# A change to a kernel

A Trainium2 kernel in Tile. Each change is traced through the code before it is run; then its result is given, and at the end why.

## The inputs

From the reference program:

~~~python
D_MODEL = 1024
BATCH = 1
SEQ = 512
DEPTH = 1
MIX_WIDTH = D_MODEL
HEAD_DIM = 64
ATTN_WIDTH = MIX_WIDTH // 2
N_Q_HEADS = ATTN_WIDTH // HEAD_DIM
N_KV_HEADS = 2
KV_GROUP = N_Q_HEADS // N_KV_HEADS
KV_WIDTH = N_KV_HEADS * HEAD_DIM
WINDOW = 128
ATTN_BLOCK = 128
LRU_WIDTH = MIX_WIDTH - ATTN_WIDTH
LRU_BLOCKS = 8
LRU_BLOCK_W = LRU_WIDTH // LRU_BLOCKS
CONV_WIDTH = 4
LRU_C = 8.0
IN_SPLITS = [ATTN_WIDTH, ATTN_WIDTH + KV_WIDTH, ATTN_WIDTH + 2 * KV_WIDTH, ATTN_WIDTH + 2 * KV_WIDTH + LRU_WIDTH]
IN_COLS = ATTN_WIDTH + 2 * KV_WIDTH + 2 * LRU_WIDTH
N_EXPERTS = 32
TOP_K = 4
D_EXPERT = D_MODEL
SWIGLU_LIMIT = 7.0
SWIGLU_ALPHA = 1.702
MOE_BLOCK = 256
EPS = 1e-6
kernel_name = "hymba_griffin_swa_sink_moe_adaln"
_drawn_inputs = setup_inputs
def setup_inputs(seed: int = 0) -> dict:
    key = jax.random.key(seed)
    ks = jax.random.split(key, 26)
    L, D, E, F = DEPTH, D_MODEL, N_EXPERTS, D_EXPERT
    nrm = lambda k, shape, s: jax.random.normal(k, shape, jnp.float32) * s
    a0 = jax.random.uniform(ks[13], (L, LRU_WIDTH), jnp.float32, minval=0.9, maxval=0.999)
    root = a0 ** (1.0 / LRU_C)
    return {
        "x": nrm(ks[0], (BATCH, SEQ, D), 1.0),
        "c": nrm(ks[1], (BATCH, D), 1.0),
        "w_ada": nrm(ks[2], (L, D, 6 * D), 0.5 * D ** -0.5),
        "b_ada": nrm(ks[3], (L, 6 * D), 0.02),
        "g_mix": 1.0 + nrm(ks[4], (L, D), 0.05),
        "w_in": nrm(ks[5], (L, D, IN_COLS), D ** -0.5),
        "conv_w": nrm(ks[6], (L, CONV_WIDTH, LRU_WIDTH), CONV_WIDTH ** -0.5),
        "conv_b": nrm(ks[7], (L, LRU_WIDTH), 0.02),
        "w_rg_a": nrm(ks[8], (L, LRU_BLOCKS, LRU_BLOCK_W, LRU_BLOCK_W), LRU_BLOCK_W ** -0.5),
        "b_rg_a": nrm(ks[9], (L, LRU_BLOCKS, LRU_BLOCK_W), 0.02),
        "w_rg_x": nrm(ks[10], (L, LRU_BLOCKS, LRU_BLOCK_W, LRU_BLOCK_W), LRU_BLOCK_W ** -0.5),
        "b_rg_x": nrm(ks[11], (L, LRU_BLOCKS, LRU_BLOCK_W), 0.02),
        "lru_lambda": jnp.log(root) - jnp.log1p(-root),
        "sinks": nrm(ks[12], (L, N_Q_HEADS), 0.5),
        "g_attn_out": 1.0 + nrm(ks[14], (L, ATTN_WIDTH), 0.05),
        "g_lru_out": 1.0 + nrm(ks[15], (L, LRU_WIDTH), 0.05),
        "w_out": nrm(ks[16], (L, MIX_WIDTH, D), MIX_WIDTH ** -0.5),
        "g_ffn": 1.0 + nrm(ks[17], (L, D), 0.05),
        "w_router": nrm(ks[18], (L, D, E), D ** -0.5),
        "b_router": nrm(ks[19], (L, E), 0.01),
        "w_gu": nrm(ks[20], (L, E, D, 2 * F), D ** -0.5),
        "b_gu": nrm(ks[21], (L, E, 2 * F), 0.02),
        "w_down": nrm(ks[22], (L, E, F, D), F ** -0.5),
        "b_down": nrm(ks[23], (L, E, D), 0.02),
        "g_final": 1.0 + nrm(ks[24], (D,), 0.05),
    }
def setup_inputs(seed=0):
    import zlib
    import numpy as np
    out = dict(_drawn_inputs(seed))
    spreads = {}
    factors = {'b_rg_a': 33.232,
     'b_rg_x': 7.266,
     'sinks': 8.0,
     'b_router': 3.459,
     'b_gu': 8.0,
     'b_down': 8.0}
    for name, (base, spread) in spreads.items():
        noise = np.random.default_rng([zlib.crc32(name.encode()), seed]).standard_normal(out[name].shape)
        drawn = base * np.exp(spread * noise) if base else spread * noise
        out[name] = __import__('jax').numpy.asarray(drawn.astype(out[name].dtype))
    for name, factor in factors.items():
        out[name] = (out[name] * factor).astype(out[name].dtype)
    return out
~~~

## The kernel

This version passes the check below. Parts that the changes do not touch are left out, as marked.

~~~python
from contextlib import ExitStack
import concourse.bass as bass
import concourse.tile as tile
from concourse import mybir
from concourse._compat import with_exitstack
FT = mybir.dt.float32
BF = mybir.dt.bfloat16
FR = mybir.dt.float32r
I32 = mybir.dt.int32
U32 = mybir.dt.uint32
AF = mybir.ActivationFunctionType
OP = mybir.AluOpType
# ... lines 13 to 16 left out
S = 512
D = 1024
NT = 4
KD = 8
HD = 64
NE = 32
# ... lines 23 to 25 left out
NSLOT = 21
DEPTH = 4
EARLY = 6
# ... lines 29 to 32 left out
def block_kernel(ctx, tc, x, c, w_ada, b_ada, g_mix, w_in, conv_w, conv_b, w_rg_a, b_rg_a, w_rg_x,
# ... lines 34 to 36 left out
    V, A, PE, G = nc.vector, nc.scalar, nc.tensor, nc.gpsimd
    MS = bass.MemoryType
    keep = ctx.enter_context(tc.tile_pool(name="keep", bufs=1))
    wk = ctx.enter_context(tc.tile_pool(name="work", bufs=1))
    ring = ctx.enter_context(tc.tile_pool(name="ring", bufs=1))
    dram = ctx.enter_context(tc.tile_pool(name="dram", bufs=1, space=MS.DRAM))
    h2_d = dram.tile([S, D], FT, name="h2_d")
    x1_d = dram.tile([S * 4, 256], FT, name="x1_d")
    mod_d = dram.tile([2, 2 * D], FT, name="mod_d")
    ctx.enter_context(tc.manual_schedule())
    psp = ctx.enter_context(tc.tile_pool(name="psum", bufs=1, space=MS.PSUM))
    pall = psp.tile([128, 8, 512], FT, name="pall")
    turn = {"b": 0, "t": 0, "s": 0}
    def bank():
        turn["b"] = (turn["b"] + 1) % 6
        return pall[:, turn["b"], :]
    def tr():
        turn["t"] ^= 1
        return pall[:, 6 + turn["t"], :]
    def slot(i, name="wc"):
        return ring.tile([128, 2048], FT, name=name, tag=f"r{i}")
    class Carve:
        def __init__(self, i):
            self.t, self.o = slot(i, f"small{i}"), 0
        def tile(self, shape, dt, name=None, **kw):
            n = 1
            for d in shape[1:]:
                n *= d
            w = n if dt != BF else n // 2
            v = self.t[:shape[0], self.o:self.o + w]
            self.o += (w + 7) // 8 * 8
            assert self.o <= 2048, name
            v = v if dt == FT else v.bitcast(dt)
            if len(shape) == 3:
                v = v.rearrange("p (a b) -> p a b", a=shape[1])
            if len(shape) == 4:
                v = v.rearrange("p (a b c) -> p a b c", a=shape[1], b=shape[2])
            return v
    pa, pb, pc, pm = [Carve(i) for i in (17, 18, 19, 20)]
    a4 = [wk.tile([128, D], FT, name=f"a{i}") for i in range(NA4)]
    a4 += [pc.tile([128, D], FT) for i in range(NA4, 7)]
    xg = wk.tile([128, D], FT, name="xg")
    gt1 = wk.tile([128, KD, 128], FT, name="gt1", tag="xT", bufs=1).rearrange("p k n -> p (k n)")
    kT0 = wk.tile([128, 512], FT, name="kT", tag="bg", bufs=1)
    vv = pb.tile([128, 512], FT, name="vv").rearrange("p (t n) -> p t n", t=NT)
    def s2():
        turn["s"] ^= 1
        i = turn["s"]
        return a4[4 + i // 2][:, (i % 2) * 512:(i % 2) * 512 + 512]
# ... lines 86 to 89 left out
    for r0, ap in ((R_C, r128(c)), (R_GMIX, r128(g_mix)), (R_SH, r128(b_ada)[:16])):
        A.dma_start(rows[r0:r0 + ap.shape[0]], ap)
    xs = a4[:4]
    for tb in range(NT):
        nc.sync.dma_start(xs[tb], x[0, tb * 128:(tb + 1) * 128, :])
    def load_ada(g, k, i):
        w = slot(i)
        nc.sync.dma_start(w, w_ada[0, k * 128:(k + 1) * 128, g * 2048:(g + 1) * 2048])
        return w
    def load_cols(i, s):
        w = slot(s).rearrange("p (k n) -> p k n", k=KD)
        nc.sync.dma_start(w, w_in[0, :, i * 256:(i + 1) * 256].rearrange("(k p) n -> p k n", p=128))
        return w
    def load_first(j):
        ws = []
        for h in range(2):
            w = slot(2 + 2 * j + h).rearrange("p (k n) -> p k n", k=KD)
# ... lines 107 to 117 left out
    jp = pb.tile([128, 128], I32, name="jp")
    G.iota(jp, pattern=[[1, 128]], base=0, channel_multiplier=-1)
# ... lines 120 to 122 left out
    G.memset(xg[:, 512:], 0.0)
# ... lines 124 to 126 left out
    wr = pb.tile([128, KD, NE], FT, name="wr")
    brb = pm.tile([128, NE], FT, name="brb")
    btg = keep.tile([128, 768], FT, name="btg")
    def rep_rows(dst, src, off, dims, n=32):
        G.dma_start(dst, bass.AP(tensor=src.tensor, offset=src.offset + off, ap=[[0, n]] + dims))
    for r0, ap in (
# ... lines 133 to 136 left out
        G.dma_start(rows2[r0 - 32:r0 - 32 + ap.shape[0]], ap)
# ... lines 138 to 142 left out
    for nm, src in (("a", w_rg_a), ("x", w_rg_x)):
        G.dma_start(wg[nm], src[0].rearrange("(b two) i j -> (two i) b j", two=2))
# ... lines 145 to 149 left out
    A.activation(xg[:, 0:32], ones, AF.Sqrt)
    cols = pm.tile([128, R_END], FT, name="cols")
    def turn_rows(src, r0, n):
        pt = tr()
        PE.transpose(pt[:, :n], src, ident[:n, :n])
# ... lines 155 to 161 left out
    def rstd_of(dst, ssq, n, w, E=V):
        v = wk.tile([128, w], FT, name="rv", tag=f"rv{w}", bufs=2)
        q = wk.tile([128, w], FT, name="rq", tag=f"rq{w}", bufs=2)
        V.tensor_scalar(v, ssq, 1.0 / n, EPS, op0=OP.mult, op1=OP.add)
        A.activation(q, v, AF.Sqrt)
# ... lines 167 to 170 left out
        E.tensor_mul(dst, q, v)
    ssq = pm.tile([128, NT, 2], FT, name="ssq")
    rs1 = pm.tile([128, NT], FT, name="rs1")
    hts = [slot(i, "hT").rearrange("p (k n) -> p k n", k=4) for i in range(2)]
# ... lines 175 to 177 left out
    def split(h, l, v, E=V):
        A.activation(h, v, AF.Copy)
        E.tensor_tensor(l, v, h, op=OP.subtract)
    def parts(i, sh, sl):
        hi[i], lo[i] = [slot(s, "wp").rearrange("p (k n) -> p k n", k=KD).bitcast(FR) for s in (sh, sl)]
# ... lines 183 to 186 left out
    def split_part(i, k0, k1, E=V):
        split(hi[i][:, k0:k1, :], lo[i][:, k0:k1, :], wi[i][:, k0:k1, :], E)
# ... lines 189 to 194 left out
    def hcol(k, sl=slice(0, S)):
        return hhs[k // 4][:, k % 4, sl], hls[k // 4][:, k % 4, sl]
    mrow0 = [xg[:, i * 256:i * 256 + 256] for i in range(2)]
    mcol0 = pb.tile([128, 2, 2], FT)
    pconv = [pall[:, i, :] for i in range(4)]
    sh1c = pm.tile([128, KD], FT, name="sh1c")
    g1c = pm.tile([128, KD], FT, name="g1c")
# ... lines 202 to 205 left out
    def ada12(g, k0, k1):
        p = tr()
        for k in range(k0, k1):
            for j in range(4):
                PE.matmul(p[32 * j:32 * j + 32], cols[:, R_C + k:R_C + k + 1].to_broadcast([128, 32]),
                          sent[g, k][:, j * 512:j * 512 + 512], start=(k == k0), stop=(k == k1 - 1),
                          tile_position=(0, 32 * j))
        V.tensor_add(mrow[:, g - 1, :], p, mrow[:, g - 1, :])
    def ada0(j):
        p = pall[:, 6 + j % 2, 0:256]
        for k in range(KD):
            for h in range(2):
                g = 2 * h + k % 2
                PE.matmul(p[32 * g:32 * g + 32], cols[:, R_C + k:R_C + k + 1].to_broadcast([128, 32]),
                          wa0[j][h][:, k, :], start=(k < 2), stop=(k >= KD - 2), tile_position=(0, 32 * g))
        A.activation(mrow0[j % 2], p, AF.Copy)
    def scaled(j):
        m = mrow0[j % 2]
        p = pall[:, 6 + j % 2, 256:].rearrange("p (i n) -> p i n", i=2)
# ... lines 225 to 229 left out
        ks = slice(2 * j, 2 * j + 2)
        V.tensor_tensor(sh1c[:, ks], p[:, 0:2], cols[:, R_SH + 2 * j:R_SH + 2 * j + 2], op=OP.add)
        V.tensor_tensor(g1c[:, ks], p[:, 2:4], cols[:, R_SC + 2 * j:R_SC + 2 * j + 2], op=OP.add)
        V.tensor_mul(g1c[:, ks], g1c[:, ks], cols[:, R_GMIX + 2 * j:R_GMIX + 2 * j + 2])
        for k in (2 * j, 2 * j + 1):
            h = hhs[k // 4][:, k % 4, :]
            A.activation(h, hT(k), AF.Identity, scale=g1c[:, k:k + 1], bias=sh1c[:, k:k + 1])
            V.tensor_scalar(hT(k), hT(k), g1c[:, k:k + 1], sh1c[:, k:k + 1], op0=OP.mult, op1=OP.add)
            V.tensor_tensor(hls[k // 4][:, k % 4, :], hT(k), h, op=OP.subtract)
    def recurrent(j, bs):
        for b in bs:
            for k in (2 * j, 2 * j + 1):
                mm3(pconv[b], *wcol(3 + b // 2, k, b % 2 * 128), *hcol(k), k == 0, k == KD - 1)
    pk = pall[:, 4, :]
    pv = pall[:, 5, :]
    def keys_values(j):
        for k in (2 * j, 2 * j + 1):
            mm3(pk, *wcol(2, k, 0), *hcol(k), k == 0, k == KD - 1)
            mm3(pv, *wcol(2, k, 128), *hcol(k), k == 0, k == KD - 1)
    def log_decay():
        V.tensor_scalar(t0, lam, -1.0, None, op0=OP.mult)
        V.tensor_tensor(t0, t0, lam, op=OP.min)
        A.activation(t0, t0, AF.Exp)
# ... lines 253 to 265 left out
    def transposed(dst, src, second=None, nxt=tr):
        for q in range(2):
            p = nxt().rearrange("p (k n) -> p k n", k=4)
            for i in range(4):
                k = 4 * q + i
                PE.transpose(p[:, i, :], src[:, k * 128:(k + 1) * 128], ident)
            if q and second:
                second.tensor_copy(dst(q), p)
            else:
                A.activation(dst(q), p, AF.Copy)
    def halves(q, sh, sl):
        hhs[q], hls[q] = [slot(s, "hp").rearrange("p (k n) -> p k n", k=4).bitcast(FR) for s in (sh, sl)]
    xn = a4[4:7] + [gt1]
    for t0_, t1_ in ((0, 1), (1, 2), (2, 4)):
        for tb in range(t0_, t1_):
            A.activation(xn[tb], xs[tb], AF.Square, accum_out=ssq[:, tb, 0:1])
# ... lines 282 to 284 left out
    for tb in range(NT):
        ts = slice(tb * 128, tb * 128 + 128)
        transposed(lambda q: hts[q][:, :, ts], xn[tb], V, lambda q=[]: q.append(0) or pall[:, (2 * tb + len(q) + 5) % 8, :])
# ... lines 288 to 325 left out
    ident4 = pm.tile([128, NE], FT, name="ident4")
    V.tensor_reduce(ident4, ident.rearrange("p (g e) -> p e g", g=4), axis=AX.X, op=OP.add)
    iota_e = pm.tile([128, NE], FT, name="iota_e")
    G.iota(iota_e, pattern=[[1, NE]], base=0, channel_multiplier=0, allow_small_or_imprecise_dtypes=True)
    tri = pm.tile([128, 128], BF, name="tri")
    V.tensor_scalar(tri, jp, 0, None, op0=OP.is_gt)
    oneb = pm.tile([128, 128], BF, name="oneb")
    V.memset(oneb, 1.0)
    posm = keep.tile([128, NT, NE], FT, name="posm")
    vals = keep.tile([128, NT, NE, 5], BF, name="vals")
    cnt = keep.tile([1, NE], I32, name="cnt")
    slots = keep.tile([128, 256], BF, name="slots")
    G.iota(slots, pattern=[[1, 256]], base=1, channel_multiplier=0,
           allow_small_or_imprecise_dtypes=True)
    rep = keep.tile([128, 128], BF, name="rep")
    repi = a4[4][:, :512].rearrange("p (t n) -> p t n", t=4)
    tmask = keep.tile([128, 4], FT, name="tmask")
    G.iota(repi, pattern=[[32, 4], [0, 4], [1, 32]], base=0, channel_multiplier=-1,
           allow_small_or_imprecise_dtypes=True)
    V.tensor_scalar(repi, repi, 0.0, None, op0=OP.is_equal)
    V.tensor_reduce(tmask, repi[:, :, :32], axis=AX.X, op=OP.add)
    reps = a4[4][:, 512:640]
# ... lines 348 to 353 left out
    G.iota(pcol, pattern=[[0, 1]], base=0, channel_multiplier=4, allow_small_or_imprecise_dtypes=True)
    V.tensor_copy(vals[:, :, :, 0], pcol[:, :, None].to_broadcast([128, NT, NE]))
# ... lines 356 to 374 left out
    G.dma_start(brb, bcast_rows(b_router, NE))
    for j in range(4):
        G.dma_start(btg[32 * j:32 * j + 32, :512].rearrange("e (two n) -> e two n", two=2),
                    b_gu[0].rearrange("e (two j n) -> e two j n", two=2, j=4)[:, :, j, :])
        G.dma_start(btg[32 * j:32 * j + 32, 512:], b_down[0, :, j * 256:(j + 1) * 256])
    for k in range(4, KD):
        send(1, k)
    def proj(col, p=None):
        p = bank() if p is None else p
        for k in range(KD):
            mm3(p, *wcol(col // 256, k, col % 256), *hcol(k), k == 0, k == KD - 1)
        return p
    def t8(i, name):
        return slot(i, name).rearrange("p (b n) -> p b n", b=4)
    xc, va, vi = t8(14, "xc"), t8(6, "va"), t8(7, "vi")
    def conv(b):
# ... lines 391 to 393 left out
        for j in range(3):
            V.scalar_tensor_tensor(xc[:, b, 3 - j:], p[:, :S - 3 + j], cw(j), xc[:, b, 3 - j:],
                                   op0=OP.mult, op1=OP.add)
    def gates(b):
# ... lines 398 to 404 left out
        A.activation(va[:, b, :], pr, AF.Sigmoid, bias=cols[:, R_BA + b:R_BA + b + 1])
        A.activation(vi[:, b, :], pi, AF.Sigmoid, bias=cols[:, R_BX + b:R_BX + b + 1])
# ... lines 407 to 409 left out
    for i in range(4):
        A.activation(kT[i // 2][i % 2 * HD:i % 2 * HD + HD], pk[i // 2 * HD:i // 2 * HD + HD], AF.Copy)
    vT = a4[5][:, :512]
    A.activation(vT, pv, AF.Copy)
# ... lines 414 to 423 left out
    def qproj(m):
        p = proj(m * 128)
        A.activation(qT[:, m, :], p, AF.Copy)
# ... lines 427 to 430 left out
    A.activation(vv, pt, AF.Copy)
# ... lines 432 to 440 left out
    for k in range(6, KD):
        send(2, k)
    for b in range(4):
        A.activation(hl[:, b, :], va[:, b, :], AF.Tanh, scale=ncoef[:, b:b + 1])
        V.tensor_scalar(hl[:, b, :], hl[:, b, :], 0.0, None, op0=OP.max)
    for b in range(4):
        A.activation(hl[:, b, :], hl[:, b, :], AF.Sqrt)
        V.tensor_mul(vi[:, b, :], vi[:, b, :], hl[:, b, :])
    def lru(b):
        A.activation(va[:, b, :], va[:, b, :], AF.Exp, scale=coef[:, b:b + 1])
# ... lines 451 to 458 left out
    g2c, sh2c = [keep.tile([128, KD], FT, name=n) for n in ("g2c", "sh2c")]
    gt2 = keep.tile([128, 256], FT, name="gt2")
    wr2 = pm.tile([128, KD, NE], FT, name="wr2")
# ... lines 462 to 466 left out
    def scores(qb):
        tsl = slice(qb * 128, (qb + 1) * 128)
        k0 = max(qb - 1, 0)
        nk = qb - k0 + 1
        off = 2 - nk
        sc = slot((1, 8)[qb % 2], "sc").rearrange("p (h a n) -> p h a n", h=8, a=2)
        pq = [pall[:, i, :].rearrange("p (i a n) -> p i a n", i=2, a=2) for i in range(4)]
        for g in range(4):
            if g % 2 == 0:
                yield
            for i in range(2):
                sl = slice(i * HD, (i + 1) * HD)
                PE.matmul(pq[g // 2 * 2 + i][:, g % 2, off:, :], qT[sl, g, tsl], kT[g // 2][sl, k0 * 128:(qb + 1) * 128],
# ... lines 480 to 482 left out
        for g in range(4):
            V.scalar_tensor_tensor(sc.rearrange("p (c g i) a n -> p c i g a n", c=2, g=2)[:, g // 2, g % 2, :, off:, :],
                                   pq[g][:, :, off:, :], HD ** -0.5,
                                   rel[:, None, off:, :].to_broadcast([128, 2, nk, 128]),
# ... lines 487 to 493 left out
    def softmax(qb):
        sc, st, off = SC[qb]
        for h in range(8):
            A.activation(sc[:, h, off:, :], sc[:, h, off:, :], AF.Exp, bias=st[:, 0, h:h + 1],
                         accum_out=st[:, 2, h:h + 1])
        A.activation(st[:, 1, :], st[:, 1, :], AF.Exp)
    def probs(qb):
# ... lines 501 to 503 left out
        V.tensor_tensor(sc[:, 0:4, off:, :], sc[:, 0:4, off:, :],
                        st[:, 3, 0:4, None, None].to_broadcast([128, 4, 2 - off, 128]), op=OP.mult)
        for h in range(4, 8):
            G.tensor_scalar(sc[:, h, off:, :], sc[:, h, off:, :], st[:, 3, h:h + 1], 0.0, op0=OP.mult, op1=OP.add)
    def values(qb, fill):
        sc, st, off = SC[qb]
        po_ = pall[:, 5, :]
        pts = {}
        steps = [(c_, a) for c_ in range(2) for a in range(off, 2)]
        for n in range(len(steps) + 1):
            if n < len(steps):
# ... lines 515 to 519 left out
                A.activation(pts[n], pp, AF.Copy)
# ... lines 521 to 528 left out
    def merge(qb, at):
        tsl = slice(qb * 128, (qb + 1) * 128)
        V.tensor_tensor(attnT[:, :, tsl], at, cols[:, R_GA:R_GA + 4, None].to_broadcast([128, 4, 128]),
                        op=OP.mult)
        sq = a4[5][:, 512:].rearrange("p (h n) -> p h n", h=4)
        A.activation(sq, at, AF.Square)
    def merged(qb, E=G):
        tsl = slice(qb * 128, (qb + 1) * 128)
        sq = a4[5][:, 512:].rearrange("p (h n) -> p h n", h=4)
# ... lines 538 to 540 left out
    lsq = a4[6][:, 512:]
    asq = xg[:, 0:512]
    def gelu(b):
# ... lines 544 to 546 left out
        A.activation(t, t, AF.Tanh)
# ... lines 548 to 564 left out
    def router_weights():
        yield
        V.tensor_tensor(wr2, wr, g2c[:, :, None].to_broadcast([128, KD, NE]), op=OP.mult)
        p = tr()
        for k in range(KD):
            if k == 4:
                yield
            PE.matmul(p[:, :NE], sh2c[:, k:k + 1].to_broadcast([128, 128]), wr[:, k, :],
                      start=(k == 0), stop=(k == KD - 1))
        V.tensor_add(brb, p[:, :NE], brb)
        yield
    woh, wol = {}, {}
    def parts_out(i, sh, sl):
        woh[i], wol[i] = [slot(s, "wop").rearrange("p (k n) -> p k n", k=2).bitcast(FR) for s in (sh, sl)]
# ... lines 579 to 584 left out
    def load_out(*which):
        for i in which:
            w = slot((9, 11, 12, 11)[i]).rearrange("p (k n) -> p k n", k=2)
# ... lines 588 to 594 left out
    def gate(m):
        p = pall[:, 4, :]
        for k in range(KD):
            mm3(p, *wcol(5 + m // 2, k, m % 2 * 128), *hcol(k), k == 0, k == KD - 1)
            if k in (1, 3):
                yield
        A.activation(gx, p, AF.Copy)
        A.activation(gts[m % 2], p, AF.Square)
# ... lines 603 to 617 left out
    gx = xg[:, 512:]
    gts = (a4[6][:, :512], a4[5][:, :512])
    def run_all(g):
        for _ in g:
            pass
# ... lines 623 to 627 left out
    run_all(scores(0))
# ... lines 629 to 631 left out
    run_all(scores(1))
# ... lines 633 to 637 left out
    run_all(gate(0))
    def after(qb, at):
        g = gelu(qb)
        softmax(qb + 1)
        next(g)
        merge(qb, at)
        if qb == 1:
            scale_out(1)
        probs(qb + 1)
        run_all(g)
        merged(qb)
    s = skip(scores(2))
    at = values(0, s)
    V.tensor_copy(sh2c, mod_cols(pb, "m2", 1)[1])
    V.tensor_copy(g2c, mod_cols(pb, "m3", 2)[0])
    after(0, at)
    run_all(s)
    run_all(gate(1))
    scale_out(0, G)
    s = skip(scores(3))
    at = values(1, s)
    after(1, at)
    run_all(s)
    parts_out(0, 15, 13)
    split_out(0, 0)
    run_all(gate(2))
# ... lines 664 to 672 left out
    at = values(2, gate_split())
# ... lines 674 to 676 left out
    after(2, at)
    run_all(router_weights())
    load_out(3)
    run_all(g3)
    run_all(gelu(3))
# ... lines 682 to 697 left out
    at = values(3, wout_1())
# ... lines 699 to 703 left out
    for i, sq in enumerate((asq, lsq)):
# ... lines 705 to 711 left out
    lg = pm.tile([128, NT, NE], FT, name="lg")
    tv = pm.tile([128, NT, 8], FT, name="tv")
    tix = pm.tile([128, NT, 8], U32, name="tix")
    sel4 = pm.tile([128, NT, TOPK, NE], FT, name="sel4")
    selb = pm.tile([128, NT, NE], BF, name="selb")
    x1 = xs
    ts_ = slot(8, "ts").rearrange("p (i n) -> p i n", i=4)
    ts_ = [ts_[:, i, :] for i in range(4)]
    turn["t4"] = 0
    h2T = slot(1, "h2T").rearrange("p (b k n) -> p b k n", b=2, k=KD)
    def assemble(tb, i):
        xt = x1[tb]
        for n in range(2):
            nsl = slice(n * 512, (n + 1) * 512)
            V.scalar_tensor_tensor(xt[:, nsl], po[tb, i, n], rsh[:, i, tb:tb + 1], xt[:, nsl],
                                   op0=OP.mult, op1=OP.add)
            if i:
                A.activation(ts_[turn["t4"]], xt[:, nsl], AF.Square, accum_out=ssq[:, tb, n:n + 1])
                turn["t4"] = (turn["t4"] + 1) % 3
    def normed(tb, E=V):
        V.tensor_add(ssq[:, tb, 0:1], ssq[:, tb, 0:1], ssq[:, tb, 1:2])
        rstd_of(rs1[:, tb:tb + 1], ssq[:, tb, 0:1], D, 1, E)
    def scaled_rows(tb):
        h2 = a4[4 + tb % 3]
        A.activation(h2, x1[tb], AF.Copy, scale=rs1[:, tb:tb + 1])
        return h2
    def store(tb):
        G.dma_start(h2_d[tb * 128:(tb + 1) * 128, :], scaled_rows(tb))
    def store_last():
        nc.sync.dma_start(h2_d[384:512, :], h2_last)
        for tb in (2, 3):
            store_x(tb, nc.sync)
    def store_x(tb, E):
        E.dma_start(x1_d.rearrange("(t j) n -> t (j n)", j=4)[tb * 128:(tb + 1) * 128, :], x1[tb])
    def turned(tb):
        xT = h2T[:, tb % 2]
        transposed(lambda q: xT[:, 4 * q:4 * q + 4, :], x1[tb])
    def router(tb):
        xT = h2T[:, tb % 2]
        p = bank() if tb + 1 < NT else pall[:, 3, :]
        for k in range(KD):
            g = k % 4
            PE.matmul(p[32 * g:32 * g + 32, :128], wr2[:, k, :], xT[:, k, :], start=(k < 4), stop=(k >= 4),
                      tile_position=(0, 32 * g))
        lt = ts_[3][:, tb * 128:tb * 128 + 128]
        A.activation(lt, p[:, :128], AF.Copy)
        lgp[tb] = (p[:, 128:128 + NE], lt)
    def summed(tb):
        p, lt = lgp[tb]
        PE.matmul(p, lt, ident4, start=True, stop=True)
        lgp[tb] = p
    lgp = {}
    def choose(tb):
        V.scalar_tensor_tensor(lg[:, tb, :], lgp[tb], rs1[:, tb:tb + 1], brb, op0=OP.mult, op1=OP.add)
        V.max(tv[:, tb, :], lg[:, tb, :])
        V.max_index(tix[:, tb, :], tv[:, tb, :], lg[:, tb, :])
        V.tensor_tensor(sel4[:, tb], iota_e[:, None, :].to_broadcast([128, TOPK, NE]),
                        tix[:, tb, :TOPK, None].to_broadcast([128, TOPK, NE]), op=OP.is_equal)
        V.tensor_reduce(selb[:, tb], sel4[:, tb].rearrange("p k e -> p e k"), axis=AX.X, op=OP.max)
    def place(tb):
        for u in range(tb):
# ... lines 773 to 780 stand in the diff
        return wk.tile(shape, dt, name=name, tag=name, bufs=bufs)
# ... lines 782 to 800 stand in the diff
            wout(3, 0)
    wout(0, 1)
    pp = pall[:, 1, :(NT + 1) * NE].rearrange("p (t e) -> p t e", e=NE)
    pick = xg[:, :512].rearrange("p (t n) -> p t n", t=NT)
    def placed(tb, E=G):
        place(tb)
        V.scalar_tensor_tensor(posm[:, tb], pp[:, tb], 1.0, selb[:, tb], op0=OP.add, op1=OP.mult)
        E.tensor_scalar(pick[:, tb], slots[:, :128], posm[:, tb, 0:1], rs1[:, tb:tb + 1],
                        op0=OP.is_equal, op1=OP.mult)
    def hot(oh, e, c, tb):
        V.tensor_scalar(oh[:, tb], slots, 256.0 * c, posm[:, tb, e:e + 1], op0=OP.add, op1=OP.is_equal)
    def hot_tile(at):
        return at[:, :NT * 128].bitcast(BF).rearrange("p (t n) -> p t n", t=NT)
    px = [pall[:, i, :].rearrange("p (k n) -> p k n", k=4) for i in (4, 2)]
    def picked(tb, *qs):
        for k in [4 * q + i for q in qs or (0, 1) for i in (3, 2, 1, 0)]:
            PE.matmul(px[k // 4][:, k % 4, :], x1[tb][:, k * 128:(k + 1) * 128], pick[:, tb],
                      start=(tb == 0 and k % 4 == 3), stop=(tb == NT - 1 and k % 4 == 0))
    for tb in range(NT - 1):
        wout(tb + 1, 1, (0,))
        if tb:
            router(tb - 1)
        if tb == 2:
            placed(0)
        wout(tb + 1, 1, (1,))
        if tb:
            summed(tb - 1)
        assemble(tb, 1)
        normed(tb)
        if tb == 1:
            choose(0)
        turned(tb)
        if tb < 2:
            store(tb)
            store_x(tb, G)
    router(2)
    assemble(3, 1)
    choose(1)
    picked(0, 1)
    turned(3)
    summed(2)
    placed(1, V)
    normed(3, G)
    picked(0, 0)
    choose(2)
    router(3)
    picked(1, 0)
    summed(3)
    placed(2, V)
    picked(1, 1)
    choose(3)
    h2f = h2T.rearrange("p b k n -> p (b k n)")
    OH = {e: hot_tile(h2f[:, 512 * i:512 * i + 512]) for i, e in enumerate((1, 0, 2))}
    some = [(tb, e) for tb in range(NT) for e in (1, 0, 2)]
# ... lines 855 to 864 left out
    bias(0)
    picked(3)
    V.tensor_copy(cnt, pp[0:1, NT, :])
    hots(8)
    xt_ = new("xT")
    for k in range(KD):
        if k < 4:
            A.activation(xt_[:, k, :], px[k // 4][:, k % 4, :], AF.Identity, scale=g2c[:, k:k + 1], bias=sh2c[:, k:k + 1])
        else:
            V.tensor_scalar(xt_[:, k, :], px[k // 4][:, k % 4, :], g2c[:, k:k + 1], sh2c[:, k:k + 1],
# ... lines 875 to 877 left out
    gsel = pm.tile([128, NT, NE], FT, name="gsel")
    def gates_of():
        V.tensor_tensor(ge, tv[:, :, :TOPK], tv[:, :, 0:1].to_broadcast([128, NT, TOPK]), op=OP.subtract)
        A.activation(ge, ge, AF.Exp)
        V.tensor_reduce(gs, ge, axis=AX.X, op=OP.add)
        V.reciprocal(gs, gs)
        V.tensor_tensor(ge, ge, gs[:, :, None].to_broadcast([128, NT, TOPK]), op=OP.mult)
        V.tensor_tensor(sel4, sel4, ge[:, :, :, None].to_broadcast([128, NT, TOPK, NE]), op=OP.mult)
        V.tensor_reduce(gsel, sel4.rearrange("p t k e -> p t e k"), axis=AX.X, op=OP.add)
        gres = pm.tile([128, NT, NE], FT, name="gres")
        for i in range(3):
            src = gres if i else gsel
            V.tensor_copy(vals[:, :, :, 2 + i], src)
            if i < 2:
                V.tensor_sub(gres, src, vals[:, :, :, 2 + i])
    state = {"i": 0}
    part = lambda i: a4[i].rearrange("p (t n) -> p t n", t=4)
    flat = lambda i: a4[i]
    INFO, XT, GI, XROW = {}, {}, {}, {}
    def prep(e, c, oh, own=None, bk=5, tbs=range(NT)):
        mk = (lambda n: own[n]) if own else new
        for tb in tbs:
            hot(oh, e, c, tb)
        yield
        where(e, c, oh, mk, bk)
        yield
        yield from spots(e, c, mk)
    def spots(e, c, mk):
        p, g1 = INFO[e, c]
        PE.matmul(p[:, 16:56], rep, g1.rearrange("p b t c -> p (b t c)"), start=True, stop=True)
        p2 = p[:, 16:56].rearrange("p (b t c) -> p b t c", b=2, t=4)
        f, si = mk("f"), mk("si")
        V.tensor_copy(f[:, 0], p2[:, :, :, 1])
        V.scalar_tensor_tensor(si, p2[:, :, :, 0], jcol, f[:, 0], op0=OP.add, op1=OP.add)
        V.tensor_copy(f[:, 1], p2[:, :, :, 3])
        V.tensor_tensor(f[:, 1], f[:, 1], p2[:, :, :, 2], op=OP.add)
        V.tensor_tensor(f[:, 1], f[:, 1], p2[:, :, :, 4], op=OP.add)
        INFO[e, c] = (si, f)
        yield
    def where(e, c, oh, mk, bk):
        p = pall[:, bk, 0:56]
        for b in range(2):
            for tb in range(NT):
                PE.matmul(p[:, 5 * b:5 * b + 5], oh[:, tb, 128 * b:128 * b + 128], vals[:, tb, e, :],
                          start=(tb == 0), stop=(tb == NT - 1))
        p3 = p[:, 0:10].rearrange("p (b c) -> p b c", b=2)
        i1 = mk("i1")
        gi = GI[e, c] = mk("gi")
        V.tensor_reduce(i1, p3[:, :, 0:2], axis=AX.X, op=OP.add)
        V.tensor_scalar(gi, i1, 0.25, 1024.0, op0=OP.mult, op1=OP.add)
        g1 = mk("g1")
        V.tensor_tensor(g1, p3[:, :, None, :].to_broadcast([128, 2, 4, 5]),
                        tmask[:, None, :, None].to_broadcast([128, 2, 4, 5]), op=OP.mult)
        INFO[e, c] = (p, g1)
    def gather(e, b, x_, reg=None):
        XROW[e, b] = x_
        def rows(p0, p1):
            G.indirect_dma_start(out=x_[p0:p1], out_offset=None, in_=h2_d,
                                 in_offset=bass.IndirectOffsetOnAxis(
                                     ap=GI[e, b // 2][p0:p1, b % 2:b % 2 + 1], axis=0),
                                 bounds_check=S - 1, oob_is_err=False)
        if reg is None:
            return rows(0, 128)
        with tc.If(reg > 128 * b + 64) as cmp:
            rows(0, 128)
        with cmp.Else():
            with tc.If(reg > 128 * b + 32) as small:
# ... lines 945 to 970 stand in the diff
            nc.sync.dma_start(w.rearrange("p (k n) -> p k n", k=2),
                              w_down[0, e, i * 256:(i + 1) * 256, :].rearrange("(k p) n -> p k n", p=128))
            for h in range(2):
                WD[e].append(w[:, h * D:(h + 1) * D].rearrange("p (j n) -> p j n", j=4))
    pg = lambda b, t: pall[:, 2 + t % 2 if b else t, :]
    pd = lambda t: pall[:, 4 + t % 2, 0:256]
    def xpose(e, b, xT):
        turn_x(e, b, xT)
        scale_x(e, b, xT, 0, 4)
    def scale_x(e, b, xT, k0, k1):
        p = pall[:, 0 if b else 6, :].rearrange("p (k n) -> p k n", k=4)
        for k in range(k0, k1):
            A.activation(xT[:, k, :], p[:, k, :], AF.Identity, scale=g2c[:, k:k + 1], bias=sh2c[:, k:k + 1])
    def turn_x(e, b, xT):
        x_ = XROW[e, b]
        for q in range(2):
            p = pall[:, (0 if b else 6) + q, :].rearrange("p (k n) -> p k n", k=4)
            for i in range(4):
                k = 4 * q + i
                PE.transpose(p[:, i, :], x_[:, k * 128:(k + 1) * 128], ident)
            if q:
                ks = slice(4, 8)
                V.tensor_tensor(xT[:, ks, :], p, g2c[:, ks, None].to_broadcast([128, 4, 128]), op=OP.mult)
# ... lines 994 to 1026 stand in the diff
        A.activation(sg, ga, AF.Sigmoid, scale=1.702)
        V.tensor_scalar(up, up, -7.0, 7.0, op0=OP.max, op1=OP.min)
        V.tensor_tensor(ga, ga, sg, op=OP.mult)
        V.scalar_tensor_tensor(ga, up, 1.0, ga, op0=OP.add, op1=OP.mult)
    def hpose(dst, src, bk, t0, t1, h=0):
        p = pall[:, bk, :].rearrange("p (t c n) -> p t c n", t=2, c=2)[:, h:h + t1 - t0]
        for t in range(t0, t1):
            for c_ in range(2):
                PE.transpose(p[:, t - t0, c_, :], src[:, t, c_ * 128:(c_ + 1) * 128], ident)
        A.activation(dst.rearrange("p t (c n) -> p t c n", c=2)[:, t0:t1], p, AF.Copy)
    def dn(e, ht, t, k0=0, k1=KD):
        w = WD[e]
        h4 = ht.rearrange("p t (c n) -> p t c n", c=2)
        for k in range(k0, k1):
# ... lines 1041 to 1049 stand in the diff
                                  in_=y, in_offset=None, bounds_check=S * 4 - 1, oob_is_err=False,
# ... lines 1051 to 1187 stand in the diff
    for tb in range(NT):
        xo.append(wchunk())
        (nc.sync, A)[tb % 2].dma_start(xo[tb][:, :D], x1_d.rearrange("(t j) n -> t (j n)", j=4)[tb * 128:(tb + 1) * 128, :])
    ss = wk.tile([128, NT], FT, name="ss")
    rs = wk.tile([128, NT], FT, name="rs")
    A.activation(rs, tmask, AF.Sqrt)
    for tb in range(NT):
        A.activation(pall[:, 2 * tb:2 * tb + 2, :].rearrange("p b n -> p (b n)"), xo[tb][:, :D], AF.Square,
                     accum_out=ss[:, tb:tb + 1])
        if tb < 3:
            (V, G, G)[tb].tensor_tensor(xo[tb][:, D:], xo[tb][:, :D], gf[:, :D], op=OP.mult)
        if tb % 2 == 0:
            continue
        rstd_of(rs[:, tb - 1:tb + 1], ss[:, tb - 1:tb + 1], D, 2)
        for u in (tb - 1, tb):
            if u < 3:
                V.tensor_scalar(xo[u][:, D:], xo[u][:, D:], rs[:, u:u + 1], None, op0=OP.mult)
            else:
                V.scalar_tensor_tensor(xo[u][:, D:], xo[u][:, :D], rs[:, u:u + 1], gf[:, :D],
                                       op0=OP.mult, op1=OP.mult)
            nc.sync.dma_start(out[0, u * 128:(u + 1) * 128, :], xo[u][:, D:])
_INS = ['x', 'c', 'w_ada', 'b_ada', 'g_mix', 'w_in', 'conv_w', 'conv_b', 'w_rg_a', 'b_rg_a', 'w_rg_x',
        'b_rg_x', 'lru_lambda', 'sinks', 'g_attn_out', 'g_lru_out', 'w_out', 'g_ffn', 'w_router',
        'b_router', 'w_gu', 'b_gu', 'w_down', 'b_down', 'g_final']
_OUTS = [((1, 512, 1024), 'float32')]
def kernel(**inputs):
    import numpy as _np
    import concourse.bacc as _bacc
    import concourse.tile as _tile
    from concourse import mybir as _mybir
    from concourse.bass_utils import run_bass_kernel_spmd as _run
    nc = _bacc.Bacc("TRN2", target_bir_lowering=False, num_devices=1)
    arrays, args = {}, []
    for name in _INS:
        a = _np.ascontiguousarray(inputs[name])
        arrays[f"in_{name}_dram"] = a
        args.append(nc.dram_tensor(f"in_{name}_dram", a.shape, _mybir.dt.from_np(a.dtype), kind="ExternalInput").ap())
    for i, (shape, dtype) in enumerate(_OUTS):
        dt = _mybir.dt.from_np(_np.dtype(dtype))
        args.append(nc.dram_tensor(f"out_{i}_dram", shape, dt, kind="ExternalOutput").ap())
    with _tile.TileContext(nc) as tc:
        block_kernel(tc, *args)
    r = _run(nc, [arrays], core_ids=[0])
    return r.results[0]["out_0_dram"]
~~~

## The check

Each version is built for the chip and then run in the instruction-level simulator with its race detector on. The run must end, and the outputs must be finite and agree with the reference within bounds. A version can fail by a data race, a semaphore race, a deadlock, NaN or inf, wrong values, a read of memory that it has not written, or a refusal by the build. The simulator fills memory that was never written with NaN and refuses most reads of bytes that still belong to an earlier tile. Tile gives a tile its slot at its first write; tiles of one tag take their slots in the order in which the code first writes them, while other ready work may be reordered; a deadlock over slots is found when the kernel is built.

## Change 1, to the kernel above

~~~diff
--- before.py
+++ after.py
@@ -773,8 +773,8 @@
             PE.matmul(pp[:, tb, :], oneb, selb[:, u, :], start=(u == 0), stop=(u == NT - 1))
         if tb < NT:
             PE.matmul(pp[:, tb, :], tri, selb[:, tb, :], start=(tb == 0), stop=True)
-    KINDS = {"g1": ([128, 2, 4, 5], BF, 4), "i1": ([128, 2], FT, 2), "gi": ([128, 2], I32, 4),
-             "f": ([128, 2, 2, 4], FT, 5), "si": ([128, 2, 4], I32, 5),
+    KINDS = {"g1": ([128, 2, 4, 5], BF, 4), "i1": ([128, 2], FT, 2), "gi": ([128, 2], I32, 5),
+             "f": ([128, 2, 2, 4], FT, 6), "si": ([128, 2, 4], I32, 6),
              "xT": ([128, KD, 128], FT, 1), "bg": ([128, 512], FT, 1)}
     def new(name):
         shape, dt, bufs = KINDS[name]
@@ -782,19 +782,16 @@
     BIAS = {}
     bd_ = wk.tile([128, 256], FT, name="bd")
     BD = [bd_] * NE
-    def spread(e, p, dst, src, copy=True):
+    def spread(e, p, dst, src):
         for j in range(4):
             PE.matmul(p[32 * j:32 * j + 32], ident[:, 32 * j + e:32 * j + e + 1].to_broadcast([128, 32]),
                       src, start=True, stop=True, tile_position=(0, 32 * j))
-        if copy:
-            A.activation(dst, p, AF.Copy)
-    def bias(e, copy=True):
+        A.activation(dst, p, AF.Copy)
+    def bias(e, bk=5):
         BIAS[e] = new("bg")
-        spread(e, pall[:, 5], BIAS[e], btg[:, :512], copy)
-    def bias_copy(e):
-        A.activation(BIAS[e], pall[:, 5], AF.Copy)
+        spread(e, pall[:, bk], BIAS[e], btg[:, :512])
     def bias2(e):
-        spread(e, pall[:, 1, :256], BD[e], btg[:, 512:])
+        spread(e, pall[:, 5, :256], BD[e], btg[:, 512:])
     for tb in range(NT):
         assemble(tb, 0)
         if tb == 0:
@@ -945,26 +942,26 @@
                 rows(0, 64)
             with small.Else():
                 rows(0, 32)
-    ORDER = (17, 14, 7, 12, 18, 11, 15, 13, 10, 9, 6, 2, 3, 4, 5, 16, 0, 8, 1, 19, 20)
+    ORDER = (17, 14, 7, 12, 18, 11, 15, 13, 10, 9, 6, 2, 3, 4, 5, 16, 0, 8, 1, 20)
     def wchunk():
         state["i"] += 1
-        return slot(ORDER[(state["i"] - 1) % NSLOT])
+        return slot(ORDER[(state["i"] - 1) % len(ORDER)])
     WG, WD = {}, {}
     paces = []
     def paced(w):
         if len(paces) >= DEPTH:
             nc.sync.value_load(paces[-DEPTH].bitcast(I32)[0:1, 0:1])
         paces.append(w)
-    def load(e, k0=0):
+    def load_gu(e, k0=0, k1=KD):
         if k0 == 0:
-            WG[e], WD[e] = [], []
-        for k in range(k0, KD):
-            if e == 1 and k == EARLY and k0 == 0:
-                return
+            WG[e] = []
+        for k in range(k0, k1):
             w = wchunk()
             paced(w)
             nc.sync.dma_start(w, w_gu[0, e, k * 128:(k + 1) * 128, :])
             WG[e].append(w.rearrange("p (two j n) -> p j two n", two=2, j=4))
+    def load_down(e):
+        WD[e] = []
         for i in range(4):
             w = wchunk()
             paced(w)
@@ -994,33 +991,22 @@
                 V.tensor_tensor(xT[:, ks, :], xT[:, ks, :], sh2c[:, ks, None].to_broadcast([128, 4, 128]),
                                 op=OP.add)
         XT[e, b] = xT
-    def nest(r, b, body, after=None, ahead=None):
+    def nest(r, b, body):
         with tc.If(r > 128 * b + 32):
             body(1)
             with tc.If(r > 128 * b + 64):
                 body(2)
                 with tc.If(r > 128 * b + 96):
-                    if ahead:
-                        with tc.If(r > 128 * b + 128) as cmp:
-                            ahead()
-                            body(3)
-                            after()
-                        with cmp.Else():
-                            body(3)
-                    else:
-                        body(3)
-                        if after:
-                            with tc.If(r > 128 * b + 128):
-                                after()
+                    body(3)
     def gu(e, b, t, k0=0, k1=KD):
         xT, w = XT[e, b], WG[e]
         for k in range(k0, k1):
             for j in range(4):
                 PE.matmul(pg(b, t)[32 * j:32 * j + 32], xT[:, k, 32 * t:32 * t + 32], w[k][:, j],
                           start=(k == 0), stop=(k == KD - 1), tile_position=(0, 32 * j))
-    def act(e, b, tiles, t):
+    def act(e, b, h, t):
         bg, p = BIAS[e], pg(b, t)
-        ga, up, sg = (h[:, t] for h in tiles)
+        ga, up, sg = h[:, t], TU[:, t % 2], TU[:, 2 + t % 2]
         V.tensor_tensor(ga, p[:, 0:256], bg[:, 0:256], op=OP.add)
         V.tensor_tensor(up, p[:, 256:512], bg[:, 256:512], op=OP.add)
         V.tensor_scalar(ga, ga, 7.0, None, op0=OP.min)
@@ -1041,9 +1027,9 @@
             for j in range(4):
                 PE.matmul(pd(t)[32 * j:32 * j + 32], h4[:, t, k % 2, 32 * (k // 2):32 * (k // 2) + 32],
                           w[k][:, j], start=(k == 0), stop=(k == KD - 1), tile_position=(0, 32 * j))
-    def put(e, b, y, t):
+    def put(e, b, t):
         si, f = INFO[e, b // 2]
-        y = y[:, t]
+        y = Y[:, t % 2]
         V.tensor_tensor(y, pd(t), BD[e], op=OP.add)
         V.scalar_tensor_tensor(y, y, f[:, 1, b % 2, t:t + 1], gt2, op0=OP.mult, op1=OP.mult)
         st = G.indirect_dma_start(out=x1_d, out_offset=bass.IndirectOffsetOnAxis(ap=si[:, b % 2, t:t + 1], axis=0),
@@ -1051,137 +1037,111 @@
                                   compute_op=OP.add)
         tc.declare_no_dep(st.ins, group=f"sc{e}", reason="an expert's slots have rows of their own")
         tc.add_to_no_dep_group(f"sc{e}", st.ins)
-    GA, HB = {b: part(i) for b, i in enumerate((0, 4, 3, 3))}, {b: part(i) for b, i in enumerate((0, 4, 1, 2))}
-    TU = (part(1), part(2))
-    T3 = (part(2), bd_[:, None, :].to_broadcast([128, 4, 256]))
-    def gate_up(e, r, own, between):
-        h0 = part(0)
-        def tile(b, tmp=TU):
-            def body(t):
-                gu(e, b, t, 0 if b else 4)
-                act(e, b, (GA[b],) + tmp, t)
-            return body
-        def second():
-            xpose(e, 1, XT[e, 0])
-            gu(e, 1, 0)
+    H = [part(0), part(2)]
+    TU, Y = part(1), part(3)
+    GA = {b: part(3 + b) for b in (1, 2, 3)}
+    T_HOT = flat(3)[:, 512:]
+    def gate_up(e, r, between):
+        def tile(t):
+            gu(e, 0, t)
+            act(e, 0, H[e % 2], t)
+        ks = (0, 2, 6, 8) if e else (0, 7, 8, 8)
+        for i in range(3):
+            gu(e, 0, 0, ks[i], ks[i + 1])
+            if i < 2:
+                between()
+        act(e, 0, H[e % 2], 0)
+        nest(r, 0, tile)
+    def down(e, r):
+        def tile(t):
+            dn(e, H[e % 2], t)
+            put(e, 0, t)
+        tile(0)
+        nest(r, 0, tile)
+    def further(e, r, own):
+        def blocks(body):
+            body(1)
             with tc.If(r > 256):
-                run_all(prep(e, 1, hot_tile(a4[2]), own, 1))
-                gather(e, 2, a4[3])
-            act(e, 1, (GA[1],) + TU, 0)
-            nest(r, 1, tile(1))
+                body(2)
+                with tc.If(r > 384):
+                    body(3)
+        def tiles(b, body):
+            body(0)
+            nest(r, b, body)
+        def products(b):
+            def tile(t):
+                gu(e, b, t)
+                act(e, b, GA[b], t)
+            xpose(e, b, XT[e, 0])
+            tiles(b, tile)
+        def turned(b):
+            hpose(GA[b], GA[b], 0, 0, 2)
+            hpose(GA[b], GA[b], 1, 2, 4)
+        def sums(b):
+            def tile(t):
+                dn(e, GA[b], t)
+                put(e, b, t)
+            tiles(b, tile)
+        with tc.If(r > 128):
             with tc.If(r > 256):
-                xpose(e, 2, XT[e, 0])
-                gu(e, 2, 0)
-                turned(1)
-                act(e, 2, (GA[2],) + TU, 0)
-                nest(r, 2, tile(2))
-                with tc.If(r > 384):
-                    turned(2)
-                    gather(e, 3, a4[3])
-                    xpose(e, 3, XT[e, 0])
-                    gu(e, 3, 0)
-                    act(e, 3, (GA[3],) + T3, 0)
-                    nest(r, 3, tile(3, T3))
-                turned_last(r)
-        k1 = 4 if e else 8
-        def first():
-            gu(e, 0, 0, k1, 8)
-            act(e, 0, (h0,) + TU, 0)
-        gu(e, 0, 0, 0, k1 - 1)
-        between()
-        gu(e, 0, 0, k1 - 1, k1)
-        between()
-        with tc.If(r > 32) as cmp:
-            gu(e, 0, 1, 0, 4)
-            with tc.If(r > 64):
-                gu(e, 0, 2, 0, 4)
-                with tc.If(r > 96):
-                    gu(e, 0, 3, 0, 4)
-            first()
-            tile(0)(1)
-            with tc.If(r > 64):
-                tile(0)(2)
-                with tc.If(r > 96):
-                    tile(0)(3)
-                    with tc.If(r > 128):
-                        second()
-        with cmp.Else():
-            first()
-    def turned(b):
-        hpose(HB[b], GA[b], 0, 0, 2)
-        hpose(HB[b], GA[b], 1, 2, 4)
-    def turned_last(r):
-        with tc.If(r > 384) as cmp:
-            turned(3)
-        with cmp.Else():
-            turned(2)
-    def turned_second(r):
-        with tc.If(r <= 256):
-            turned(1)
-    def down(e, r):
-        def tile(b):
-            def body(t):
-                dn(e, HB[b], t)
-                put(e, b, part(3), t)
-            return body
-        def block(b):
-            tile(b)(0)
-            nest(r, b, tile(b), (lambda: block(b + 1)) if b < 3 else None)
-        nest(r, 0, tile(0), lambda: block(1), lambda: turned_second(r))
-    load(0)
-    load(1)
+                run_all(prep(e, 1, hot_tile(T_HOT), own, 1))
+                gather(e, 2, flat(5))
+                gather(e, 3, flat(6))
+            blocks(products)
+            blocks(turned)
+            blocks(sums)
+    load_gu(0)
+    load_gu(1, 0, EARLY)
     store_last()
     XT[0, 0] = xt_
     count = lambda e: nc.values_load(cnt[0:1, e:e + 1], engines=WORKERS, min_val=0, max_val=S)
     rn = count(0)
+    rp = None
+    def second_rows(e):
+        with tc.If(G.value_load(cnt[0:1, e:e + 1], min_val=0, max_val=S) > 128):
+            gather(e, 1, flat(4))
     for e in range(NE):
-        if e and e + 1 < NE:
-            load(e + 1)
         own = {n: new(n) for n in ("g1", "i1", "gi", "f", "si")}
         r = rn
-        def second_rows():
-            with tc.If(G.value_load(cnt[0:1, e:e + 1], min_val=0, max_val=S) > 128):
-                gather(e, 1, a4[3])
         if e:
-            second_rows()
-        prs = [prep(e + 2, 0, hot_tile(a4[4]))] if e + 2 < NE else []
+            if e + 1 < NE:
+                gather(e + 1, 0, xg, G.value_load(cnt[0:1, e + 1:e + 2], min_val=0, max_val=S))
+            second_rows(e)
+        prs = [prep(e + 2, 0, hot_tile(T_HOT))] if e + 2 < NE else []
         if e == 0:
             prs = [prep(u, 0, OH[u], None, bk, ()) for u, bk in ((1, 5), (0, 7), (2, 4))]
         for pr in prs:
             next(pr)
         if e == 0:
             gates_of()
-        h0 = part(0)
         def between():
             for pr in prs:
                 next(pr, None)
             if e == 0 and (1, 0) not in XROW:
                 gather(1, 0, xg)
-                second_rows()
+                second_rows(0)
                 nc.sync.value_load(xg.bitcast(I32)[0:1, 0:1])
-                load(1, EARLY)
-        gate_up(e, r, own, between)
+                load_gu(1, EARLY)
+        gate_up(e, r, between)
         for pr in prs:
             run_all(pr)
         if e + 1 < NE:
-            turn_x(e + 1, 0, xt_)
-            scale_x(e + 1, 0, xt_, 0, 2)
-            bias(e + 1, False)
-        hpose(h0, h0, 4, 0, 1)
+            rn = count(e + 1)
+        if e:
+            down(e - 1, rp)
+        load_down(e)
+        further(e, r, own)
+        if e + 2 < NE:
+            load_gu(e + 2)
         if e + 1 < NE:
-            bias_copy(e + 1)
-            scale_x(e + 1, 0, xt_, 2, 4)
+            turn_x(e + 1, 0, new("xT"))
+            scale_x(e + 1, 0, XT[e + 1, 0], 0, 4)
+            bias(e + 1, 4)
         bias2(e)
-        if e + 1 < NE:
-            rn = count(e + 1)
-        if e + 2 < NE:
-            gather(e + 2, 0, xg, G.value_load(cnt[0:1, e + 2:e + 3], min_val=0, max_val=S))
-        dn(e, h0, 0, 0, 4)
-        hpose(h0, h0, 0, 1, 3)
-        hpose(h0, h0, 1, 3, 4, 1)
-        dn(e, h0, 0, 4, 8)
-        put(e, 0, part(3), 0)
-        down(e, r)
+        hpose(H[e % 2], H[e % 2], 2, 0, 2)
+        hpose(H[e % 2], H[e % 2], 3, 2, 4)
+        rp = r
+    down(NE - 1, rp)
     gf = wchunk()
     nc.sync.dma_start(gf[:, :D], bcast_rows(g_final, D))
     xo = []
~~~

### Trace

1. The hunks, in order.
 - KINDS: `gi` bufs 4 to 5, `f` and `si` 5 to 6.
 - `spread`/`bias`: the `copy` option goes; `bias` takes a bank (default 5); `bias2` moves from bank 1 to bank 5; `bias_copy` is gone.
 - ORDER: slot 19 leaves, so the weight ring has 20 tags. `load` becomes `load_gu` (8 chunks) and `load_down` (4 chunks).
 - `nest` loses `after` and `ahead`. `act` takes `h` and uses `TU`. `put` writes `Y[:, t % 2]`.
 - `gate_up`, `down` and the new `further`: H in a4[0] and a4[2], TU in a4[1], Y and T_HOT in a4[3], GA in a4[4], a4[5], a4[6].
 - Main loop: `down(e - 1)` now runs after `gate_up(e)`. Then come `load_down(e)`, `further(e)`, `load_gu(e + 2)`, the next transpose, the biases and `hpose`.

2. KINDS growth per partition: `gi` is [128, 2] I32, 8 bytes; `f` is 64 bytes; `si` is 32 bytes. That is 104 bytes before padding, and slot padding keeps it small. The absolute total cannot be formed from the printed lines.
 For `si`, in iteration e the live tiles are those of e-1 (read by `down(e - 1)`), e, e+1, e+2 (made by `prep(e + 2)`) and `own`. In `e - 1`, `own` ended with `further(e - 1)`. Five live tiles fit in six slots.
 For `gi`, the live ones are e (`second_rows`), e+1 (`gather(e + 1, ...)`), e+2 and own: four in five.

3. Scratch overlap. `Y = part(3)` with index t % 2 covers columns 0 to 511 of a4[3]. `T_HOT = flat(3)[:, 512:]` covers 512 to 1023, and `hot_tile` takes 512 floats as 4 x 256 bf16. They are disjoint.
 `H[e % 2]` alternates a4[0] and a4[2]. Iteration 1 writes a4[2] in `gate_up(1)` while a4[0] still waits for `down(0)`. Iteration 2 writes a4[0] after that down. This closes.

4. GA and the gathered rows. `gather(e, 1, flat(4))` fills a4[4], and `products(1)` runs `xpose(e, 1, ...)`, which reads it, before `act` writes GA[1] in the same a4[4]. Blocks 2 and 3 do likewise in a4[5] and a4[6]. `second_rows(e + 1)` comes after `further(e)`. Does the ring reuse the carve that holds the later a4 entries? `pc` is Carve 19, and 19 has left ORDER, so no chunk touches it.

5. PSUM. At the tail, `turn_x` takes banks 6 and 7, `bias(e + 1, 4)` bank 4, `bias2` bank 5 and `hpose` banks 2 and 3. `pd` uses 4 and 5, and `pg(0, t)` uses 0 to 3. Each reuse is of the one `pall` tile, whose accesses are tracked, so the order comes from dependencies. `prep` for e > 0 is done with `p` in bank 5 by `run_all(pr)`, and `down(e - 1)` follows that. No loss is seen.

6. The weight ring, counted by chunk. Before the loop, `load_gu(0)` takes chunks 0..7 and `load_gu(1, 0, EARLY)` takes 8..13.
 In iteration 0, `load_gu(1, EARLY)` takes 14 and 15, `load_down(0)` takes 16..19, and after `further(0)` `load_gu(2)` takes 20..27. Modulo 20 those are positions 0..7, the tiles of WG[0]. Their last readers are in `gate_up(0)` and `further(0)`, both earlier. This closes.

7. Iteration 1. `gate_up(1)` reads WG[1], chunks 8..15. `down(0)` reads chunks 16..19. `load_down(1)` takes chunks 28..31, positions 8..11: tags r10, r9, r6, r2. Those tags hold WG[1][0..3]. Is WG[1] finished?
 The next line is `further(e, r, own)`, whose `products` calls `gu(e, b, t)` with k from 0 to 7 and `w = WG[e]`. It reads `w[0]` to `w[3]`, so the tiles in positions 8..11 still have readers to come.

8. Is this only the first trip? G_e starts at chunk 12e - 4 for e >= 1 (8, 20, 32). D_e starts at 16 + 12e. The difference is 20, the ring's length. In iteration 2, `load_down(2)` takes 40..43 over chunks 20..23, which are WG[2][0..3]. In iteration 31, D_31 begins at 388 over 368, where G_31 begins. Every expert from 1 on has it.

9. Can work be reordered around it? The pool has `bufs=1` and one tag per slot, so the D_1 tiles get their slot only once WG[1][0..3] are released, which needs every accessor, those in `products` included. `sums`, in the same `with tc.If(r > 128):`, runs `dn`, which reads `WD[e]`, the D_1 tiles. An If is scheduled as one discrete unit.
 So the If needs D_1 written, D_1's first write needs the slot, and the slot needs the If finished. Moving the load after the If does not break that, since the If reads it. Program order under `manual_schedule` also has the load first. The cycle does not depend on run-time counts, since the readers stand in the built code either way.

10. `paced` in the same load: chunk 28 waits by `value_load` on the chunk four before it, chunk 24 of G_2, which is already loaded. It adds no cycle and removes none.

11. The down bias. `put` does `V.tensor_tensor(y, pd(t), BD[e], op=OP.add)`, and all BD entries are the single `bd_`. `bias2(e)` comes after `further(e)`. For `down(e - 1)` in iteration e, `bd_` holds the row of e-1, as it should. In `further(e)` it still holds e-1's row, so blocks beyond 128 rows of expert e take a neighbour's `b_down`, whose spread is 8 x 0.02.
 In iteration 0 no printed line has written `bd_` by then; lines 855 to 864 are left out. This matters at run time only where a count exceeds 128.

12. The first-tile split. For e = 0, ks is (0, 7, 8, 8). k = 0..6 run, then `between()` loads chunks 14 and 15, then k = 7, then `between()` again. The third range is empty. For e > 0, 0..2, 2..6 and 6..8 cover all 8, with start at k = 0 and stop at k = 7. This closes. `new("xT")` follows `further(e)`, the last reader of XT[e, 0].

13. Ranking. The ring cycle of steps 7 to 9 is structural and falls at the build, at expert 1's down load. The stale or unwritten bias of step 11 shows when the run takes a branch with more than 128 rows, unless the builder already objects to a read of an unwritten tile in iteration 0, which the printed lines do not settle. The forecast is a deadlock over slots: four down chunks wait for gate-up chunks that are released only after a block that reads the down chunks.

Verdict before the run: it deadlocks (chance of passing: 3 in 100).

### Result

The version deadlocked.

~~~text
DeadlockException: Deadlock detected!
Tile wc_3682 (needed by I-3685, InstDMACopy from kernel.py::968) is waiting for a slot of tag 'r10' of pool 'ring' (bufs=1); all of that tag's slots are held by wc_1853.
If the tiles on a line above must be live at the same time, raise bufs= for their tag or give some of them another tag.
  line 1188, in kernel: with _tile.TileContext(nc) as tc:
~~~

## Trying a fix

Step 7: `wc_3682` is D_1's first chunk, at line 968, and `wc_1853`, holding `r10`, is WG[1][0]. Down weights need slots that `down(e - 1)` frees, apart from the gate-up ring. Step 11's stale `bd_` needs `bias2(e)` before `further(e)`.

~~~diff
--- before.py
+++ after.py
@@ -946,5 +946,5 @@
     def wchunk():
         state["i"] += 1
-        return slot(ORDER[(state["i"] - 1) % len(ORDER)])
+        return slot(ORDER[(state["i"] - 1) % 16])
     WG, WD = {}, {}
     paces = []
@@ -964,5 +964,5 @@
         WD[e] = []
         for i in range(4):
-            w = wchunk()
+            w = slot(ORDER[16 + i])
             paced(w)
             nc.sync.dma_start(w.rearrange("p (k n) -> p k n", k=2),
@@ -1130,4 +1130,5 @@
         if e:
             down(e - 1, rp)
+        bias2(e)
         load_down(e)
         further(e, r, own)
@@ -1138,5 +1139,4 @@
             scale_x(e + 1, 0, XT[e + 1, 0], 0, 4)
             bias(e + 1, 4)
-        bias2(e)
         hpose(H[e % 2], H[e % 2], 2, 0, 2)
         hpose(H[e % 2], H[e % 2], 3, 2, 4)
~~~

Sixteen gate-up slots hold two experts, and G_(e+2) follows `further(e)`. D_e takes `r0`, `r8`, `r1` and `r20` after `down(e - 1)`, so both cycles close. The first 20 chunks keep their slots. `bias2(e)` now serves both `further(e)` and the later `down(e)`. The remaining risk is what the deadlock hid: register pressure from three live counts, or a fault in left-out lines. A pass is more likely than not. Chance of passing: 76 in 100.

The patched version passed the check.

The run confirms the separate down slots, though not on a chip. It cures the cycle and keeps the reordered loop; the gate-up ring gives up sharing all 20 tags. The `bias2(e)` move mends step 11's order, but no run tested it alone, and a count above 128 was not shown. The forecast's "both cycles close" is wrong: there was one cycle, since `G_(e+2)` already followed `further(e)`. The register worry did not come true.

## Why change 1 failed

The rule that decides is that a tag with one buffer passes on only when every accessor of its tile is done, so a load must not displace a tile that shares a later reader block with it. It comes from `bufs=1`, the 20 tags and the message.

Before the change, `load(e + 1)` fetched an expert whole, an iteration ahead: even where its last chunks displaced `WG[e]`, nothing that read `WG[e]` also waited for the new down chunks.

On a chip. The build stops while the instructions are being ordered, so no program exists and nothing reaches a chip.

The trace in hindsight. The trace's forecast was right. Step 7 decided it, and step 9 showed that moving the load after the If is no way out.

Step 8 is false: "D_31 begins at 388 over 368". `load_gu(e + 2)` stops after e = 29, so `D_30` begins at 376 and `D_31` at 380, over 360..363, which are `WG[30][4..7]` and already finished. "Every expert from 1 on has it" therefore holds for 1 to 30 only.

Step 11's second fault, `BD[e]` one expert behind in `sums`, was not run by itself. The patched version lacks it, since `bias2(e)` stands between `down(e - 1, rp)` and `further(e, r, own)`. Its iteration 0 remark leaned on left-out lines. The result leaves open whether that order alone would have failed.

To carry over. When a change splits loads over a ring of single-buffer tags, number the chunks modulo the ring's length and check that no reader of the displaced chunk has to wait for the new load. A reader may stand after the load in the code, as `gate_up(e)` did before the change, if it does not have to wait for the new load. If one later block reads both the old and the new chunk, reordering the load alone cannot help while the new chunk still takes the old one's slot; give the two kinds of chunk slots of their own, or split the block.
